# A change to a kernel

A Trainium2 kernel in Tile. Each change is traced through the code before it is run; then its result is given, and at the end why.

## The inputs

From the reference program:

~~~python
D_MODEL = 1024
BATCH = 1
SEQ = 1024
DEPTH = 2
N_META = 16
NORM_EPS = 1e-6
SSM_D_INNER = 2 * D_MODEL
SSM_HEAD_DIM = 64
SSM_HEADS = SSM_D_INNER // SSM_HEAD_DIM
SSM_GROUPS = 4
SSM_HEADS_PER_GROUP = SSM_HEADS // SSM_GROUPS
SSM_STATE = 128
SSM_CONV = 4
SSM_CHUNK = 256
SSM_CONV_DIM = SSM_D_INNER + 2 * SSM_GROUPS * SSM_STATE
SSM_IN_DIM = SSM_D_INNER + SSM_CONV_DIM + SSM_HEADS
SB_HEAD_DIM = 64
SB_HEADS = D_MODEL // SB_HEAD_DIM
SB_WIDTH = SB_HEADS * SB_HEAD_DIM
SB_Q_BLOCK = 128
D_FF = 256 * ((8 * D_MODEL // 3 + 255) // 256)
FFN_CONV = 3
kernel_name = 'hybrid_ssd_stickbreaking_yoco'
_drawn_inputs = setup_inputs
def setup_inputs(seed: int = 0) -> dict:
    key = jax.random.key(seed)
    ks = jax.random.split(key, 32)
    n_a = DEPTH // 2
    n_b = DEPTH - n_a
    f32 = jnp.float32
    def nrm(k, shape, scale):
        return jax.random.normal(k, shape, f32) * scale
    def gain(k, shape):
        return 1.0 + 0.02 * jax.random.normal(k, shape, f32)
    dt0 = jnp.exp(jax.random.uniform(ks[6], (n_a, SSM_HEADS), f32, np.log(1e-3), np.log(1e-1)))
    dt_bias = dt0 + jnp.log(-jnp.expm1(-dt0))
    return {
        'x': jax.random.normal(ks[0], (BATCH, SEQ, D_MODEL), f32),
        'meta_tokens': nrm(ks[1], (N_META, D_MODEL), 1.0),
        'ssd_norm': gain(ks[2], (n_a, D_MODEL)),
        'ssd_w_in': nrm(ks[3], (n_a, D_MODEL, SSM_IN_DIM), D_MODEL ** -0.5),
        'ssd_conv_w': nrm(ks[4], (n_a, SSM_CONV, SSM_CONV_DIM), SSM_CONV ** -0.5),
        'ssd_conv_b': nrm(ks[5], (n_a, SSM_CONV_DIM), 0.02),
        'ssd_dt_bias': dt_bias,
        'ssd_a_log': jnp.log(jax.random.uniform(ks[7], (n_a, SSM_HEADS), f32, 1.0, 16.0)),
        'ssd_d_skip': jax.random.uniform(ks[8], (n_a, SSM_HEADS), f32, 0.5, 1.5),
        'ssd_gate_norm': gain(ks[9], (n_a, SSM_D_INNER)),
        'ssd_w_out': nrm(ks[10], (n_a, SSM_D_INNER, D_MODEL), SSM_D_INNER ** -0.5),
        'kv_norm': gain(ks[11], (D_MODEL,)),
        'w_kv': nrm(ks[12], (D_MODEL, 2 * SB_WIDTH), D_MODEL ** -0.5),
        'sb_norm': gain(ks[13], (n_b, D_MODEL)),
        'sb_w_q': nrm(ks[14], (n_b, D_MODEL, SB_WIDTH), D_MODEL ** -0.5),
        'sb_w_o': nrm(ks[15], (n_b, SB_WIDTH, D_MODEL), SB_WIDTH ** -0.5),
        'ffn_norm': gain(ks[16], (DEPTH, D_MODEL)),
        'ffn_w_up': nrm(ks[17], (DEPTH, D_MODEL, 2 * D_FF), D_MODEL ** -0.5),
        'ffn_conv_w': nrm(ks[18], (DEPTH, FFN_CONV, 2 * D_FF), FFN_CONV ** -0.5),
        'ffn_conv_b': nrm(ks[19], (DEPTH, 2 * D_FF), 0.02),
        'ffn_w_down': nrm(ks[20], (DEPTH, D_FF, D_MODEL), D_FF ** -0.5),
        'final_norm': gain(ks[21], (D_MODEL,)),
    }
def setup_inputs(seed=0):
    import zlib
    import numpy as np
    out = dict(_drawn_inputs(seed))
    spreads = {}
    factors = {'ssd_gate_norm': 3.409,
     'kv_norm': 6.223,
     'sb_norm': 8.0,
     'ffn_norm': 3.678,
     'ffn_conv_b': 3.706,
     'final_norm': 2.754}
    for name, (base, spread) in spreads.items():
        noise = np.random.default_rng([zlib.crc32(name.encode()), seed]).standard_normal(out[name].shape)
        drawn = base * np.exp(spread * noise) if base else spread * noise
        out[name] = jnp.asarray(drawn.astype(out[name].dtype))
    for name, factor in factors.items():
        out[name] = (out[name] * factor).astype(out[name].dtype)
    return out
~~~

## The kernel

This version passes the check below.

~~~python
from contextlib import ExitStack
import concourse.bass as bass
import concourse.tile as tile
from concourse import mybir
from concourse._compat import with_exitstack
F32 = mybir.dt.float32
F32R = mybir.dt.float32r
AF = mybir.ActivationFunctionType
ALU = mybir.AluOpType
P = 128
D = 1024
KD = D // P
META = 16
SEQ = 1024
L = META + SEQ
EPS = 1e-6
CB = 116
CH = [(c * CB, min(CB, L - c * CB)) for c in range(9)]
TT = [(0, 348), (348, 348), (696, 344)]
TW = 352
HALO = 4
GROUPS = 4
GH = 8
HEADS = GROUPS * GH
DI = 2048
ST = 128
FF = 2816
KF = FF // P
PAIRS = 8
SCALE = 0.125
_PAR = {}
_n = 0
for _name, _w in (
    ("ssd_norm", KD), ("ffn_norm0", KD), ("ffn_norm1", KD), ("kv_norm", KD), ("sb_norm", KD),
    ("gate_norm", 16), ("ssd_conv_b", 24), ("ssd_conv_w", 24 * 4),
    ("ffn_conv_b0", 44), ("ffn_conv_b1", 44), ("ffn_conv_w0", 44 * 3), ("ffn_conv_w1", 44 * 3),
):
    _PAR[_name] = (_n, _w)
    _n += _w
NPAR = _n
class Trunk:
    def __init__(self, ctx, tc, a):
        self.tc, self.nc, self.a = tc, tc.nc, a
        nc = self.nc
        self.cp = ctx.enter_context(tc.tile_pool(name="cp", bufs=1))
        self.tp = ctx.enter_context(tc.tile_pool(name="tp", bufs=84))
        self.up = ctx.enter_context(tc.tile_pool(name="up", bufs=8))
        self.wp = ctx.enter_context(tc.tile_pool(name="wp", bufs=3))
        self.mp = ctx.enter_context(tc.tile_pool(name="mp", bufs=2, space=bass.MemoryType.PSUM))
        self.sp = ctx.enter_context(tc.tile_pool(name="sp", bufs=4, space=bass.MemoryType.PSUM))
        self.dp = ctx.enter_context(tc.tile_pool(name="dp", bufs=1, space=bass.MemoryType.DRAM))
        self.n = 0
        self.consts()
    def nm(self, s):
        self.n += 1
        return f"{s}_{self.n}"
    def T(self, s, dt=F32):
        return self.tp.tile([P, TW], dt, tag="T", name=self.nm(s))
    def tmp(self, s):
        return self.up.tile([P, TW], F32, tag="U", name=self.nm(s))
    def mm(self, s="mm"):
        return self.mp.tile([P, 512], F32, tag="mm", name=self.nm(s))
    def sm(self, s="sm"):
        return self.sp.tile([P, 512], F32, tag="sm", name=self.nm(s))
    def lg(self, s="lg"):
        return self.sp.tile([P, 512], F32, tag="lg", name=self.nm(s), bufs=2)
    def small(self, s):
        return self.cp.tile([P, 4], F32, tag=s, name=self.nm(s), bufs=4)
    def par(self, name, i=0, w=1):
        o, _ = _PAR[name]
        return self.params[:, o + i : o + i + w]
    def consts(self):
        nc, cp = self.nc, self.cp
        self.params = cp.tile([P, NPAR], F32, tag="params", name="params")
        nc.gpsimd.dma_start(self.params, self.a["params"])
        self.ident = cp.tile([P, P], F32, tag="ident", name="ident")
        nc.gpsimd.memset(self.ident, 0.0)
        nc.gpsimd.affine_select(out=self.ident, in_=self.ident, compare_op=ALU.not_equal, fill=1.0, base=0,
                                pattern=[[-1, P]], channel_multiplier=1)
        self.mean_d = cp.tile([P, P], F32, tag="mean_d", name="mean_d")
        nc.vector.memset(self.mean_d, 1.0 / D)
        self.mean_g = cp.tile([P, P], F32, tag="mean_g", name="mean_g")
        nc.vector.memset(self.mean_g, GROUPS / DI)
        self.one = cp.tile([P, 1], F32, tag="one", name="one")
        nc.vector.memset(self.one, 1.0)
        self.ones = cp.tile([P, P], F32, tag="ones", name="ones")
        nc.vector.memset(self.ones, 1.0)
        self.zero = cp.tile([P, HALO], F32, tag="zero", name="zero")
        nc.vector.memset(self.zero, 0.0)
        self.past = cp.tile([P, CB], F32, tag="past", name="past")
        nc.gpsimd.memset(self.past, 1.0)
        nc.gpsimd.affine_select(out=self.past, in_=self.past, compare_op=ALU.is_ge, fill=0.0, base=0,
                                pattern=[[1, CB]], channel_multiplier=-1)
    def load_w(self, src, n, gain=None, pool=None, tags=("wh", "wl"), bufs=None):
        nc = self.nc
        pool = pool or self.wp
        w32 = self.wp.tile([P, 1024], F32, tag="w32", name=self.nm("w32"))
        nc.sync.dma_start(w32[:, :n], src)
        if gain is not None:
            v = w32[:, :n].rearrange("p (k c) -> p k c", k=KD)
            g = gain.unsqueeze(2).to_broadcast([P, KD, n // KD])
            nc.gpsimd.tensor_tensor(v, v, g, op=ALU.mult)
        wh = pool.tile([P, 1024], F32R, tag=tags[0], name=self.nm("wh"))
        wl = pool.tile([P, 1024], F32R, tag=tags[1], name=self.nm("wl"))
        nc.scalar.activation(wh[:, :n], w32[:, :n], AF.Copy)
        nc.gpsimd.tensor_tensor(wl[:, :n], w32[:, :n], wh[:, :n].bitcast(F32), op=ALU.subtract)
        return wh, wl
    def mm3(self, out, wh, wl, uh, ul, first, last):
        mm = self.nc.tensor.matmul
        mm(out, wh, uh, start=first, stop=False)
        mm(out, wh, ul, start=False, stop=False)
        mm(out, wl, uh, start=False, stop=last)
    def split(self, t, n, s):
        nc = self.nc
        hi, lo = self.T(s + "h", F32R), self.T(s + "l", F32R)
        nc.scalar.activation(hi[:, :n], t[:, :n], AF.Copy)
        nc.vector.tensor_tensor(lo[:, :n], t[:, :n], hi[:, :n].bitcast(F32), op=ALU.subtract)
        return hi, lo
    def rstd(self, accs, n, mean):
        nc = self.nc
        ps = self.sm("ms")
        for i, acc in enumerate(accs):
            nc.tensor.matmul(ps[:, :n], mean, acc[:, :n], start=i == 0, stop=i == len(accs) - 1)
        y, b = self.tmp("y"), accs[0]
        nc.scalar.activation(y[:, :n], ps[:, :n], AF.Ln)
        nc.scalar.activation(y[:, :n], y[:, :n], AF.Exp, scale=-0.5)
        nc.vector.tensor_tensor(b[:, :n], y[:, :n], y[:, :n], op=ALU.mult)
        nc.vector.tensor_tensor(b[:, :n], b[:, :n], ps[:, :n], op=ALU.mult)
        nc.vector.tensor_scalar(b[:, :n], b[:, :n], -0.5, 1.5, op0=ALU.mult, op1=ALU.add)
        nc.vector.tensor_tensor(y[:, :n], y[:, :n], b[:, :n], op=ALU.mult)
        return y
    def token_rstd(self, ss, m, k, raw=True):
        nc = self.nc
        y, b = self.small("ty"), self.small("tb")
        if raw:
            nc.vector.tensor_scalar(ss[:m, :k], ss[:m, :k], 1.0 / D, EPS, op0=ALU.mult, op1=ALU.add)
        nc.scalar.activation(y[:m, :k], ss[:m, :k], AF.Ln)
        nc.scalar.activation(y[:m, :k], y[:m, :k], AF.Exp, scale=-0.5)
        nc.vector.tensor_tensor(b[:m, :k], y[:m, :k], y[:m, :k], op=ALU.mult)
        nc.vector.tensor_tensor(b[:m, :k], b[:m, :k], ss[:m, :k], op=ALU.mult)
        nc.vector.tensor_scalar(b[:m, :k], b[:m, :k], -0.5, 1.5, op0=ALU.mult, op1=ALU.add)
        nc.vector.tensor_tensor(y[:m, :k], y[:m, :k], b[:m, :k], op=ALU.mult)
        return y
    def square_sum(self, tiles, n, width):
        nc = self.nc
        out = []
        for i, part in enumerate((tiles[:5], tiles[5:])):
            acc = None
            for t in part:
                q = self.tmp("sq")
                nc.scalar.activation(q[:, :n], t[:, :n], AF.Square)
                if acc is None:
                    acc, first = q, i == 0
                elif first:
                    nc.vector.scalar_tensor_tensor(acc[:, :n], acc[:, :n], EPS * width / P, q[:, :n], op0=ALU.add, op1=ALU.add)
                    first = False
                else:
                    (nc.gpsimd if i else nc.vector).tensor_tensor(acc[:, :n], acc[:, :n], q[:, :n], op=ALU.add)
            out.append(acc)
        return out
    def norm(self, h, j, gain, prev, halo=True):
        n = TT[j][1]
        r = self.rstd(self.square_sum([h[k][j] for k in range(KD)], n, D), n, self.mean_d)
        return self.scaled(h, r, j, gain, prev, halo)
    def scaled(self, h, r, j, gain, prev, halo):
        nc = self.nc
        n = TT[j][1]
        out = []
        for k in range(KD):
            u = self.tmp("u")
            g = None
            if k in (2, 4, 6):
                nc.gpsimd.tensor_tensor(u[:, :n], h[k][j][:, :n], r[:, :n], op=ALU.mult)
                g = None if gain is None else self.par(gain, k)
            elif gain is None:
                nc.vector.tensor_tensor(u[:, :n], h[k][j][:, :n], r[:, :n], op=ALU.mult)
            else:
                nc.vector.scalar_tensor_tensor(u[:, :n], h[k][j][:, :n], self.par(gain, k), r[:, :n], op0=ALU.mult, op1=ALU.mult)
            out.append(self.parts(u[:, :n], n, j, g, prev[k] if halo and j else None, halo))
        return out
    def parts(self, u, n, j, g, prev, halo):
        nc = self.nc
        hi, lo = self.T("uh", F32R), self.T("ul", F32R)
        if halo:
            for t, i in ((hi, 0), (lo, 1)):
                src = self.zero if j == 0 else prev[i][:, TT[j - 1][1] : TT[j - 1][1] + HALO].bitcast(F32)
                nc.gpsimd.tensor_copy(t[:, :HALO], src)
        h, l = hi[:, HALO : HALO + n], lo[:, HALO : HALO + n]
        if g is None:
            nc.scalar.activation(h, u, AF.Copy)
            nc.vector.tensor_tensor(l, u, h.bitcast(F32), op=ALU.subtract)
        else:
            nc.scalar.activation(h, u, AF.Copy, scale=g)
            nc.vector.scalar_tensor_tensor(l, u, g, h.bitcast(F32), op0=ALU.mult, op1=ALU.subtract)
        return hi, lo
    def project(self, w, u, j, halo, m=P, kb=KD):
        n = TT[j][1]
        ps = self.mm()
        o, e = HALO - halo, HALO + n
        for k in range(kb):
            hi, lo = u[j][k]
            self.mm3(ps[:m, : halo + n], w[0][:, k * m : k * m + m], w[1][:, k * m : k * m + m], hi[:, o:e], lo[:, o:e], k == 0, k == kb - 1)
        return ps
    def conv(self, ps, out, n, taps, halo, wcol, bcol):
        nc = self.nc
        o = halo - taps + 1
        nc.scalar.activation(out, ps[:, o : o + n], AF.Identity, scale=wcol(0), bias=bcol)
        for i in range(1, taps):
            nc.vector.scalar_tensor_tensor(out, ps[:, o + i : o + i + n], wcol(i), out, op0=ALU.mult, op1=ALU.add)
    def load_x(self, pool):
        nc, a = self.nc, self.a
        ss = self.cp.tile([P, 9], F32, tag="ss0", name="ss0")
        nc.vector.memset(ss, 1.0)
        d = self.dp.tile([KD, P, L], F32, tag="h0_d", name="h0_d")
        h = [[None] * 3 for _ in range(KD)]
        us = []
        for j, (s0, nn) in enumerate(TT):
            xs = []
            for c in range(3 * j, 3 * j + 3):
                t0, n = CH[c]
                xt = pool.tile([P, D], F32, tag="x", name=self.nm("x"), bufs=7)
                if c == 0:
                    nc.gpsimd.dma_start(xt[:META, :], a["meta"])
                    nc.scalar.dma_start(xt[META:n, :], a["x"][: n - META, :])
                else:
                    nc.scalar.dma_start(xt[:n, :], a["x"][t0 - META : t0 - META + n, :])
                junk = pool.tile([P, D], mybir.dt.bfloat16, tag="junk", name=self.nm("junk"), bufs=2)
                nc.scalar.activation(junk[:n, :], xt[:n, :], AF.Square, accum_out=ss[:n, c : c + 1])
                xs.append(xt)
            r = self.token_rstd(ss[:, 3 * j : 3 * j + 3], CB, 3)
            pr = self.sm("r")
            for i in range(3):
                n = CH[3 * j + i][1]
                diag = pool.tile([P, CB], F32, tag="diag", name=self.nm("diag"), bufs=3)
                nc.vector.tensor_scalar(diag[:n, :n], self.ident[:n, :n], r[:n, i : i + 1], None, op0=ALU.mult)
                nc.tensor.matmul(pr[:, i * CB : i * CB + n], self.ones[:n, :], diag[:n, :n], start=True, stop=True)
            rb = self.tmp("r")
            nc.vector.tensor_copy(rb[:, :nn], pr[:, :nn])
            for k in range(KD):
                ps = (self.lg if k % 2 else self.mm)("xT")
                for i in range(3):
                    n = CH[3 * j + i][1]
                    nc.tensor.transpose(ps[:, i * CB : i * CB + n], xs[i][:n, k * P : k * P + P], self.ident[:n, :n])
                h[k][j] = self.T("h")
                if k % 2:
                    nc.scalar.activation(h[k][j][:, :nn], ps[:, :nn], AF.Copy)
                else:
                    nc.vector.tensor_copy(h[k][j][:, :nn], ps[:, :nn])
                nc.gpsimd.dma_start(d[k, :, s0 : s0 + nn], h[k][j][:, :nn])
            us.append(self.scaled(h, rb, j, "ssd_norm", us[-1] if j else None, True))
        return d, us
    def spill(self, tiles, name, js=range(3)):
        d = self.dp.tile([len(tiles), P, L], F32, tag=name, name=name)
        for j in js:
            self.spill_tile(tiles, d, j)
        return d
    def spill_tile(self, tiles, d, j):
        t0, n = TT[j]
        for k in range(len(tiles)):
            self.nc.gpsimd.dma_start(d[k, :, t0 : t0 + n], tiles[k][j][:, :n])
    def fetch(self, d, k, j, s):
        t0, n = TT[j]
        t = self.T(s)
        self.nc.sync.dma_start(t[:, :n], d[k, :, t0 : t0 + n])
        return t
    def accumulate(self, h, f, j, w, ks):
        n = TT[j][1]
        ps = self.mm("acc")
        for i, (wt, (hi, lo)) in enumerate(ks):
            wh, wl = w(i, f)
            self.mm3(ps[:, :n], wh, wl, hi[:, :n], lo[:, :n], i == 0, i == len(ks) - 1)
        self.nc.vector.tensor_tensor(h[f][j][:, :n], h[f][j][:, :n], ps[:, :n], op=ALU.add)
    def dt_path(self, u):
        nc, cp, a = self.nc, self.cp, self.a
        H, C = HEADS, 9 * HEADS
        w = self.load_w(a["w_dt"], KD * H)
        rows = [self.T("rows") for _ in range(3)]
        nc.gpsimd.memset(rows[2][:H, TT[2][1] : 3 * CB], 0.0)
        for j in range(3):
            n = TT[j][1]
            ps = self.project(w, u, j, 0, m=H)
            nc.scalar.activation(rows[j][:H, :n], ps[:H, :n], AF.Identity, bias=self.dtb)
        pv = self.sm("dt")
        for c in range(9):
            nc.tensor.transpose(pv[:CB, c * H : c * H + H], rows[c // 3][:H, (c % 3) * CB : (c % 3) * CB + CB], self.ident[:H, :H])
        self.cols = cp.tile([P, 3, 9, H], F32, tag="cols", name="cols")
        R = slice(0, CB), slice(0, C)
        dt, acs, dte = (self.cols[:CB, i].rearrange("p c h -> p (c h)") for i in range(3))
        e, q, s = (self.tmp("dt")[R] for _ in range(3))
        tt, stt, ts = nc.vector.tensor_tensor, nc.vector.scalar_tensor_tensor, nc.vector.tensor_scalar
        v = pv[R]
        nc.scalar.activation(e, v, AF.Abs)
        nc.scalar.activation(e, e, AF.Exp, scale=-1.0)
        ts(q, e, 2.0, None, op0=ALU.add)
        nc.vector.reciprocal(q, q)
        tt(s, e, q, op=ALU.mult)
        tt(e, s, s, op=ALU.mult)
        ts(q, e, 1.0 / 17.0, None, op0=ALU.mult)
        for c in (15, 13, 11, 9, 7, 5, 3):
            stt(q, q, 1.0 / c, e, op0=ALU.add, op1=ALU.mult)
        stt(q, q, 1.0, s, op0=ALU.add, op1=ALU.mult)
        ts(q, q, 2.0, None, op0=ALU.mult)
        stt(dt, v, 0.0, q, op0=ALU.max, op1=ALU.add)
        nc.gpsimd.affine_select(out=dt, in_=dt, compare_op=ALU.is_ge, fill=0.0, base=L - 1, pattern=[[-CB, 9], [0, H]], channel_multiplier=-1)
        tt(e.rearrange("p (c h) -> p c h", h=H), self.cols[:CB, 0], self.aneg[:CB].unsqueeze(1).to_broadcast([CB, 9, H]), op=ALU.mult)
        pa, pe = self.sm("acs"), self.sm("end")
        nc.tensor.matmul(pa[R], self.past[:CB, :CB], e, start=True, stop=True)
        nc.tensor.matmul(pe[:, :C], self.ones[:CB, :], e, start=True, stop=True)
        nc.vector.tensor_copy(acs, pa[R])
        self.cd = cp.tile([P, 9, H], F32, tag="cd", name="cd")
        nc.scalar.activation(self.cd.rearrange("p c h -> p (c h)"), pe[:, :C], AF.Exp)
        tt(dte, pe[R], acs, op=ALU.subtract)
        nc.scalar.activation(dte, dte, AF.Exp)
        self.acs_d = self.dp.tile([GROUPS, 9, GH, CB], F32, tag="acs_d", name="acs_d")
        self.ea_d = self.dp.tile([GROUPS, 9, GH, CB], F32, tag="ea_d", name="ea_d")
        for j in range(3):
            pr = self.sm("rows")
            for i in range(3):
                nc.tensor.transpose(pr[:H, i * CB : i * CB + CB], self.cols[:CB, 1, 3 * j + i, :], self.ident[:CB, :CB])
            ea = self.T("ea")
            nc.vector.tensor_copy(rows[j][:H, : 3 * CB], pr[:H, : 3 * CB])
            nc.scalar.activation(ea[:H, : 3 * CB], pr[:H, : 3 * CB], AF.Exp)
            for d, t in ((self.acs_d, rows[j]), (self.ea_d, ea)):
                for g in range(GROUPS):
                    nc.sync.dma_start(d[g, 3 * j : 3 * j + 3].rearrange("c h l -> h c l"),
                                      t[GH * g : GH * g + GH, : 3 * CB].rearrange("h (c l) -> h c l", l=CB))
    def in_block(self, u, col, cv):
        nc = self.nc
        w = self.load_w(self.a["w_in"][col // P], D)
        out = []
        for j in range(3):
            n = TT[j][1]
            ps = self.project(w, u, j, HALO)
            t = self.T("xbc")
            self.conv(ps, t[:, :n], n, 4, HALO, lambda i: self.par("ssd_conv_w", cv * 4 + i), self.par("ssd_conv_b", cv))
            nc.scalar.activation(t[:, :n], t[:, :n], AF.Silu)
            out.append(t)
        return out
    def in_group(self, u, g):
        x = [self.in_block(u, DI + (4 * g + q) * P, 4 * g + q) for q in range(4)]
        b = self.in_block(u, 2 * DI + g * P, 16 + g)
        c = self.in_block(u, 2 * DI + (GROUPS + g) * P, 20 + g)
        return x, b, c
    def ssd(self, g, x, bt, ct, pool):
        nc = self.nc
        h0 = GH * g
        tt = nc.vector.tensor_tensor
        state = None
        for c, (t0, n) in enumerate(CH):
            j, o = c // 3, (c % 3) * CB
            e = o + n
            dk = pool.tile([P, 1024], F32, tag="D", name=self.nm("D"))
            dk = dk[:n, : GH * CB].rearrange("p (h l) -> p h l", h=GH)
            nc.sync.dma_start(dk, self.acs_d[g, c].unsqueeze(0).to_broadcast([n, GH, CB]))
            dk = dk[:, :, :n]
            acs = self.cols[:n, 1, c, h0 : h0 + GH]
            nc.gpsimd.tensor_tensor(dk, dk, acs.unsqueeze(2).to_broadcast([n, GH, n]), op=ALU.subtract)
            nc.vector.tensor_scalar(dk, dk, 0.0, None, op0=ALU.min)
            nc.scalar.activation(dk, dk, AF.Exp)
            pcb = self.sm("cb")
            nc.tensor.matmul(pcb[:n, :n], bt[j][:, o:e], ct[j][:, o:e], start=True, stop=True)
            cbm = pool.tile([P, CB], F32, tag="cbm", name=self.nm("cbm"), bufs=2)
            tt(cbm[:n, :n], pcb[:n, :n], self.past[:n, :n], op=ALU.mult)
            tt(dk, dk, cbm[:n, :n].unsqueeze(1).to_broadcast([n, GH, n]), op=ALU.mult)
            if c:
                ce = pool.tile([P, GH * CB], F32, tag="E", name=self.nm("E"), bufs=2)
                ce = ce.rearrange("p (h l) -> p h l", h=GH)
                nc.sync.dma_start(ce, self.ea_d[g, c].unsqueeze(0).to_broadcast([P, GH, CB]))
                ce = ce[:, :, :n]
                nc.gpsimd.tensor_tensor(ce, ce, ct[j][:, o:e].unsqueeze(1).to_broadcast([P, GH, n]), op=ALU.mult)
            px = self.lg("px")
            for q in range(4):
                nc.tensor.transpose(px[:n, q * P : q * P + P], x[q][j][:, o:e], self.ident)
            px = px[:n].rearrange("p (h d) -> p h d", h=GH)
            xdt = pool.tile([P, GH, 64], F32, tag="xdt", name=self.nm("xdt"), bufs=2)
            tt(xdt[:n], px, self.cols[:n, 0, c, h0 : h0 + GH].unsqueeze(2).to_broadcast([n, GH, 64]), op=ALU.mult)
            py = self.sm("y")
            for i in range(GH):
                q, r = i // 2, 64 * (i % 2)
                y = py[r : r + 64, q * CB : q * CB + n]
                nc.tensor.matmul(y, xdt[:n, i, :], dk[:, i, :], start=True, stop=c == 0)
                if c:
                    nc.tensor.matmul(y, state[:, i, :], ce[:, i, :], start=False, stop=True)
            if c < 8:
                xde = pool.tile([P, GH, 64], F32, tag="xde", name=self.nm("xde"), bufs=2)
                nc.gpsimd.tensor_tensor(xde[:n], xdt[:n], self.cols[:n, 2, c, h0 : h0 + GH].unsqueeze(2).to_broadcast([n, GH, 64]), op=ALU.mult)
                pb = self.sm("pb")
                nc.tensor.transpose(pb[:n, :P], bt[j][:, o:e], self.ident)
                bk = pool.tile([P, P], F32, tag="bk", name=self.nm("bk"), bufs=2)
                nc.scalar.activation(bk[:n], pb[:n, :P], AF.Copy)
                ps = self.lg("S")
                nc.tensor.matmul(ps, bk[:n], xde[:n].rearrange("p h d -> p (h d)"), start=True, stop=True)
                new = pool.tile([P, GH, 64], F32, tag="state", name=self.nm("state"), bufs=2)
                psv = ps.rearrange("p (h d) -> p h d", h=GH)
                if c == 0:
                    nc.scalar.activation(new, psv, AF.Copy)
                else:
                    nc.gpsimd.tensor_tensor(new, state, self.cd[:, c, h0 : h0 + GH].unsqueeze(2).to_broadcast([P, GH, 64]), op=ALU.mult)
                    tt(new, new, psv, op=ALU.add)
                state = new
            for q in range(4):
                nc.vector.scalar_tensor_tensor(x[q][j][:, o:e], x[q][j][:, o:e], self.dskip[:, 4 * g + q : 4 * g + q + 1],
                                               py[:, q * CB : q * CB + n], op0=ALU.mult, op1=ALU.add)
    def gate(self, u, g, x):
        nc = self.nc
        tt = nc.vector.tensor_tensor
        acc = [None] * 3
        for q in range(4):
            w = self.load_w(self.a["w_in"][4 * g + q], D)
            for j in range(3):
                n = TT[j][1]
                ps = self.project(w, u, j, 0)
                z = self.tmp("z")
                nc.scalar.activation(z[:, :n], ps[:, :n], AF.Silu)
                xq = x[q][j]
                tt(xq[:, :n], xq[:, :n], z[:, :n], op=ALU.mult)
                nc.scalar.activation(z[:, :n], xq[:, :n], AF.Square)
                if q == 0:
                    acc[j] = z
                elif q == 1:
                    nc.vector.scalar_tensor_tensor(acc[j][:, :n], acc[j][:, :n], EPS * (DI // GROUPS) / P, z[:, :n], op0=ALU.add, op1=ALU.add)
                else:
                    tt(acc[j][:, :n], acc[j][:, :n], z[:, :n], op=ALU.add)
        for j in range(3):
            n = TT[j][1]
            r = self.rstd([acc[j]], n, self.mean_g)
            for q in range(4):
                nc.vector.scalar_tensor_tensor(x[q][j][:, :n], x[q][j][:, :n], self.par("gate_norm", 4 * g + q), r[:, :n], op0=ALU.mult, op1=ALU.mult)
    def mixer(self, pool, fpool):
        nc, cp, a = self.nc, self.cp, self.a
        self.dtb = cp.tile([HEADS, 1], F32, tag="dtb", name="dtb")
        nc.gpsimd.dma_start(self.dtb, a["dt_bias"])
        self.aneg = cp.tile([P, HEADS], F32, tag="aneg", name="aneg")
        nc.gpsimd.dma_start(self.aneg, a["a_log"].to_broadcast([P, HEADS]))
        nc.scalar.activation(self.aneg, self.aneg, AF.Exp)
        nc.vector.tensor_scalar(self.aneg, self.aneg, -1.0, None, op0=ALU.mult)
        self.dskip = cp.tile([P, 16], F32, tag="dskip", name="dskip")
        for i in range(2):
            nc.gpsimd.dma_start(self.dskip[64 * i : 64 * i + 64, :], a["d_skip"][i].unsqueeze(0).to_broadcast([64, 16]))
        with self.tc.tile_pool(name="start", bufs=3) as pool:
            hd, u = self.load_x(pool)
        self.dt_path(u)
        with self.tc.tile_pool(name="ssd", bufs=3) as pool:
            ys, yd = [None] * 4, [None] * 4
            xbc = self.in_group(u, 0)
            for g in range(GROUPS):
                self.ssd(g, *xbc, pool)
                ys[g] = xbc[0]
                if g < 3:
                    xbc = self.in_group(u, g + 1)
                self.gate(u, g, ys[g])
                if g < 2:
                    yd[g] = self.spill(ys[g], f"y{g}_d")
        return hd, ys, yd
    def out_proj(self, hd, ys, yd, fpool):
        a = self.a
        h = [[None] * 3 for _ in range(KD)]
        for g in range(3):
            ops = [[None] * 4 for _ in range(3)]
            for j in range(3):
                for q in range(4):
                    t = self.fetch(yd[g], q, j, "y") if yd[g] is not None else ys[g][q][j]
                    ops[j][q] = self.split(t, TT[j][1], "y")
            for f in range(KD):
                w = self.load_w(a["w_out_f"][g, f], 4 * P)
                for j in range(3):
                    if g == 0:
                        h[f][j] = self.fetch(hd, f, j, "h")
                    self.accumulate(h, f, j, lambda i, f: (w[0][:, i * P : i * P + P], w[1][:, i * P : i * P + P]),
                                    [(None, ops[j][q]) for q in range(4)])
        ops = [[self.split(ys[3][q][j], TT[j][1], "y") for q in range(4)] for j in range(3)]
        ws = [self.load_wd(a["w_out"][12 + i], fpool if i else None) for i in range(4)]
        u = []
        for j in range(3):
            for f in range(KD):
                self.accumulate(h, f, j, lambda i, f: (ws[i][0][:, f * P : f * P + P], ws[i][1][:, f * P : f * P + P]),
                                [(None, ops[j][i]) for i in range(4)])
            u.append(self.norm(h, j, "ffn_norm0", u[-1] if j else None))
        return h, u
    def load_wd(self, src, fpool):
        return self.load_w(src, D, pool=fpool, tags=("wdh", "wdl") if fpool else ("wh", "wl"))
    def ffn(self, layer, h, u, fpool, after):
        nc, a = self.nc, self.a
        cw, cb = f"ffn_conv_w{layer}", f"ffn_conv_b{layer}"
        res = []
        for s in [(i, i + 1) for i in range(0, KF - 4, 2)] + [tuple(range(KF - 4, KF))]:
            gv = []
            for b in s:
                wg = self.load_w(a["w_up"][layer, b], D)
                wv = self.load_w(a["w_up"][layer, KF + b], D)
                tiles = []
                for j in range(3):
                    n = TT[j][1]
                    pg = self.project(wg, u, j, 2)
                    tg = self.tmp("g")
                    self.conv(pg, tg[:, :n], n, 3, 2, lambda i: self.par(cw, b * 3 + i), self.par(cb, b))
                    nc.scalar.activation(tg[:, :n], tg[:, :n], AF.Silu)
                    pv = self.project(wv, u, j, 2)
                    tv = self.tmp("v")
                    self.conv(pv, tv[:, :n], n, 3, 2, lambda i: self.par(cw, (KF + b) * 3 + i), self.par(cb, KF + b))
                    nc.vector.tensor_tensor(tg[:, :n], tg[:, :n], tv[:, :n], op=ALU.mult)
                    hi = self.T("gh", F32R)
                    lo = self.T("gl", F32R) if b >= KF - 2 else fpool.tile([P, TW], F32R, tag="gl", name=self.nm("gl"), bufs=8)
                    nc.scalar.activation(hi[:, :n], tg[:, :n], AF.Copy)
                    nc.vector.tensor_tensor(lo[:, :n], tg[:, :n], hi[:, :n].bitcast(F32), op=ALU.subtract)
                    tiles.append((hi, lo))
                gv.append(tiles)
            ws = [self.load_wd(a["w_down"][layer, b], fpool if i < 3 else None) for i, b in enumerate(s)]
            for j in range(3):
                for f in range(KD):
                    self.accumulate(h, f, j, lambda i, f: (ws[i][0][:, f * P : f * P + P], ws[i][1][:, f * P : f * P + P]),
                                    [(None, t[j]) for t in gv])
                if s[-1] == KF - 1:
                    res.append(after(j, res))
        return res
    def qkv(self, u, p, pool, res):
        nc, a = self.nc, self.a
        sub = ALU.subtract
        kv = self.par("kv_norm", 0, KD)
        w = self.load_w(a["w_kv"][p], D, gain=kv)
        ks = [[], []]
        for j in range(3):
            n = TT[j][1]
            ps = self.project(w, u, j, 0)
            for i in range(2):
                t = self.T("k", F32R)
                r, s = slice(64 * i, 64 * i + 64), slice(64 - 64 * i, 128 - 64 * i)
                nc.scalar.activation(t[r, :n], ps[r, :n], AF.Copy)
                nc.vector.tensor_tensor(t[s, :n], ps[r, :n], t[r, :n].bitcast(F32), op=sub)
                ks[i].append(t)
            yield 1
        w = self.load_w(a["w_q"][p], D, gain=self.par("sb_norm", 0, KD))
        q = []
        for j in range(3):
            n = TT[j][1]
            ps = self.project(w, u, j, 0)
            t = self.T("q")
            nc.scalar.activation(t[:, :n], ps[:, :n], AF.Copy)
            q.append(t)
            yield 1
        w = self.load_w(a["w_kv"][PAIRS + p], D, gain=kv)
        v = pool.tile([P, 9, P], F32, tag="v", name=self.nm("v"), bufs=2)
        for j in range(3):
            n = TT[j][1]
            ps = self.project(w, u, j, 0)
            t = self.tmp("v")
            nc.vector.tensor_copy(t[:, :n], ps[:, :n])
            pv = self.sm("pv")
            for i in range(3):
                c = 3 * j + i
                m = CH[c][1]
                nc.tensor.transpose(pv[:m, i * P : i * P + P], t[:, i * CB : i * CB + m], self.ident)
            if j < 2:
                nc.vector.tensor_copy(v[:CB, 3 * j : 3 * j + 3].rearrange("p c d -> p (c d)"), pv[:CB, : 3 * P])
            else:
                nc.vector.tensor_copy(v[:CB, 6:8].rearrange("p c d -> p (c d)"), pv[:CB, : 2 * P])
                nc.vector.tensor_copy(v[: CH[8][1], 8], pv[: CH[8][1], 2 * P : 3 * P])
            yield 1
        res.append((ks, q, v))
    def attend(self, p, ks, q, v, pool, od):
        nc = self.nc
        tt = nc.vector.tensor_tensor
        qd = o = None
        for i, (t0, nt) in enumerate(CH):
            j, c0 = i // 3, (i % 3) * CB
            S = t0 + nt
            if i % 3 == 0:
                o = self.T("o")
                qd = self.stack(q[j], TT[j][1])
            po = self.sm("po")
            prev = [None, None]
            for jj in range(j, -1, -1):
                s0 = TT[jj][0]
                m = min(TT[jj][1], S - s0)
                blocks = range(3 * jj, min(3 * jj + 3, i + 1))
                wt = []
                for a in range(2):
                    ps = self.lg()
                    for x in range(2):
                        nc.tensor.matmul(ps[:nt, :m], qd[a][x][:, c0 : c0 + nt], ks[a][jj][:, :m], start=x == 0, stop=x == 1)
                    kp = pool.tile([P, TW], F32, tag="kp", name=self.nm("kp"), bufs=7)
                    bt = pool.tile([P, TW], F32, tag="bt", name=self.nm("bt"), bufs=7)
                    nc.scalar.activation(kp[:nt, :m], ps[:nt, :m], AF.Sigmoid, scale=-SCALE)
                    nc.scalar.activation(bt[:nt, :m], ps[:nt, :m], AF.Sigmoid, scale=SCALE)
                    if jj == j:
                        for t, fill in ((kp, 1.0), (bt, 0.0)):
                            nc.gpsimd.affine_select(out=t[:nt, c0 : c0 + nt], in_=t[:nt, c0 : c0 + nt], compare_op=ALU.is_gt, fill=fill,
                                                    base=0, pattern=[[-1, nt]], channel_multiplier=1)
                        nc.gpsimd.memset(kp[:nt, m : m + 1], 1.0)
                        init = 1.0
                    else:
                        nc.gpsimd.tensor_copy(kp[:nt, m : m + 1], prev[a][:nt, 0:1])
                        init = prev[a][:nt, 0:1]
                    rev = kp[:nt, :m][:, ::-1]
                    nc.vector.tensor_tensor_scan(rev, rev, self.one[:nt].to_broadcast([nt, m]), init, ALU.mult, ALU.mult)
                    tt(bt[:nt, :m], bt[:nt, :m], kp[:nt, 1 : m + 1], op=ALU.mult)
                    prev[a] = kp
                    pt = self.sm("wT")
                    for x, c in enumerate(blocks):
                        ns = CH[c][1]
                        nc.tensor.transpose(pt[:ns, x * CB : x * CB + nt], bt[:nt, x * CB : x * CB + ns], self.ident[:nt, :nt])
                    t = pool.tile([P, 3, CB], F32, tag="wt", name=self.nm("wt"), bufs=4)
                    spans = [(0, len(blocks), CB)] if CH[blocks[-1]][1] == CB else [(0, 2, CB), (2, 3, CH[8][1])]
                    for x, y, ns in spans:
                        src = pt[:ns, : 3 * CB].rearrange("p (c t) -> p c t", t=CB)[:, x:y, :nt]
                        if a:
                            nc.vector.tensor_copy(t[:ns, x:y, :nt], src)
                        else:
                            nc.scalar.activation(t[:ns, x:y, :nt], src, AF.Copy)
                    wt.append(t)
                for x, c in enumerate(blocks):
                    ns = CH[c][1]
                    for a in range(2):
                        nc.tensor.matmul(po[64 * a : 64 * a + 64, :nt], v[:ns, c, 64 * a : 64 * a + 64], wt[a][:ns, x, :nt],
                                         start=jj == j and x == 0, stop=jj == 0 and c == blocks[-1])
                yield m
            nc.scalar.activation(o[:, c0 : c0 + nt], po[:, :nt], AF.Copy)
            if i % 3 == 2:
                nc.gpsimd.dma_start(od[p, :, TT[j][0] : S], o[:, : TT[j][1]])
    def stack(self, q, n):
        nc = self.nc
        out = []
        for a in range(2):
            r = slice(64 * a, 64 * a + 64)
            hi, lo = self.T("qh", F32R), self.T("ql", F32R)
            for h in (slice(0, 64), slice(64, 128)):
                nc.scalar.activation(hi[h, :n], q[r, :n], AF.Copy)
            for h in (slice(0, 64), slice(64, 128)):
                nc.vector.tensor_tensor(lo[h, :n], q[r, :n], hi[r, :n].bitcast(F32), op=ALU.subtract)
            out.append((hi, lo))
        return out
    def attention(self, u, pool):
        od = self.dp.tile([PAIRS, P, L], F32, tag="o_d", name="o_d")
        nxt = []
        for _ in self.qkv(u, 0, pool, nxt):
            pass
        for p in range(PAIRS):
            cur, nxt = nxt[0], []
            other = self.qkv(u, p + 1, pool, nxt) if p + 1 < PAIRS else iter(())
            done, given = 0, 0
            for work in self.attend(p, *cur, pool, od):
                done += work
                while given < 9 * done / 5220 and next(other, None) is not None:
                    given += 1
            for _ in other:
                pass
        return od
    def o_proj(self, hd, od):
        a = self.a
        h = [[None] * 3 for _ in range(KD)]
        ops = [[None] * PAIRS for _ in range(3)]
        first = PAIRS - 2
        def operand(p, j):
            ops[j][p] = self.split(self.fetch(od, p, j, "o"), TT[j][1], "o")
        for p in range(first):
            for j in range(3):
                operand(p, j)
        for f in range(KD):
            w = self.load_w(a["w_o_f"][f], first * P)
            for j in range(3):
                h[f][j] = self.fetch(hd, f, j, "h")
                self.accumulate(h, f, j, lambda i, f: (w[0][:, i * P : i * P + P], w[1][:, i * P : i * P + P]),
                                [(None, ops[j][p]) for p in range(first)])
        for p in range(first, PAIRS):
            for j in range(3):
                operand(p, j)
        ws = [self.load_w(a["w_o"][first + i], D) for i in range(2)]
        u = []
        for j in range(3):
            for f in range(KD):
                self.accumulate(h, f, j, lambda i, f: (ws[i][0][:, f * P : f * P + P], ws[i][1][:, f * P : f * P + P]),
                                [(None, ops[j][first + i]) for i in range(2)])
            u.append(self.norm(h, j, "ffn_norm1", u[-1] if j else None))
        return h, u
    def finish(self, h, j):
        nc, out = self.nc, self.a["out"]
        if j == 0:
            self.gfin = self.wp.tile([P, D], F32, tag="w32", name="gfin")
            nc.sync.dma_start(self.gfin, self.a["final_norm"].to_broadcast([P, D]))
        n = TT[j][1]
        accs = self.square_sum([h[k][j] for k in range(KD)], n, D)
        pss, ss = self.sm("fs"), self.small("fs")
        for i in range(3):
            m = CH[3 * j + i][1]
            for x, acc in enumerate(accs):
                nc.tensor.matmul(pss[:m, i : i + 1], acc[:, i * CB : i * CB + m], self.mean_d[:, 0:1], start=x == 0, stop=x == 1)
        if CH[3 * j + 2][1] < CB:
            nc.vector.memset(ss, 1.0)
            nc.vector.tensor_copy(ss[:CB, 0:2], pss[:CB, 0:2])
            nc.vector.tensor_copy(ss[: CH[8][1], 2:3], pss[: CH[8][1], 2:3])
        else:
            nc.vector.tensor_copy(ss[:CB, 0:3], pss[:CB, 0:3])
        r = self.token_rstd(ss, CB, 3, False)
        for i in range(3):
            c = 3 * j + i
            t0, m = CH[c]
            y = self.wp.tile([P, D], F32, tag="w32", name=self.nm("y"))
            for b in range(2):
                w = slice(512 * b, 512 * b + 512)
                p = (self.lg if b else self.sm)("fin")
                for k in range(4):
                    nc.tensor.transpose(p[:m, k * P : k * P + P], h[4 * b + k][j][:, i * CB : i * CB + m], self.ident)
                if b and i < 2:
                    nc.scalar.activation(y[:m, w], p[:m], AF.Copy, scale=r[:m, i : i + 1])
                    nc.gpsimd.tensor_tensor(y[:m, w], y[:m, w], self.gfin[:m, w], op=ALU.mult)
                else:
                    nc.vector.scalar_tensor_tensor(y[:m, w], p[:m], r[:m, i : i + 1], self.gfin[:m, w], op0=ALU.mult, op1=ALU.mult)
            s = META if c == 0 else 0
            nc.sync.dma_start(out[t0 + s - META : t0 + m - META, :], y[s:m, :])
    def run(self):
        tc = self.tc
        hd, ys, yd = self.mixer(None, None)
        with tc.tile_pool(name="ff0", bufs=3) as fpool:
            h, u = self.out_proj(hd, ys, yd, fpool)
            h1 = self.dp.tile([KD, P, L], F32, tag="h1_d", name="h1_d")
            def to_attention(j, res):
                u = self.norm(h, j, None, None, halo=False)
                self.spill_tile(h, h1, j)
                return u
            u = self.ffn(0, h, u, fpool, to_attention)
        with tc.tile_pool(name="att", bufs=2) as pool:
            od = self.attention(u, pool)
        with tc.tile_pool(name="ff1", bufs=3) as fpool:
            h, u = self.o_proj(h1, od)
            self.ffn(1, h, u, fpool, lambda j, res: self.finish(h, j))
@with_exitstack
def trunk_kernel(ctx: ExitStack, tc: tile.TileContext, a):
    Trunk(ctx, tc, a).run()
def _layout(i):
    import numpy as np
    def cols(v):
        return np.ascontiguousarray(v.reshape(-1, P).T)
    def conv(w):
        return np.ascontiguousarray(w.reshape(w.shape[0], -1, P).transpose(2, 1, 0)).reshape(P, -1)
    def blocks(w):
        k, f = w.shape
        return np.ascontiguousarray(w.reshape(k // P, P, f // P, P).transpose(2, 1, 0, 3)).reshape(f // P, P, -1)
    w_in = i["ssd_w_in"][0]
    w_out = i["ssd_w_out"][0]
    w_o = i["sb_w_o"][0]
    params = np.concatenate([
        cols(i["ssd_norm"][0]), cols(i["ffn_norm"][0]), cols(i["ffn_norm"][1]), cols(i["kv_norm"]), cols(i["sb_norm"][0]),
        cols(i["ssd_gate_norm"][0]), cols(i["ssd_conv_b"][0]), conv(i["ssd_conv_w"][0]),
        cols(i["ffn_conv_b"][0]), cols(i["ffn_conv_b"][1]), conv(i["ffn_conv_w"][0]), conv(i["ffn_conv_w"][1]),
    ], axis=1)
    c = np.ascontiguousarray
    return {
        "x": c(i["x"][0]),
        "meta": c(i["meta_tokens"]),
        "params": c(params),
        "w_in": blocks(w_in[:, : w_in.shape[1] - HEADS]),
        "w_dt": c(w_in[:, -HEADS:].reshape(KD, P, HEADS).transpose(1, 0, 2)).reshape(P, -1),
        "dt_bias": c(i["ssd_dt_bias"][0][:, None]),
        "a_log": c(i["ssd_a_log"]),
        "d_skip": c(i["ssd_d_skip"][0].reshape(16, 2).T),
        "w_out_f": c(w_out[: 12 * P].reshape(3, 4, P, KD, P).transpose(0, 3, 2, 1, 4)).reshape(3, KD, P, -1),
        "w_out": c(w_out.reshape(16, P, D)),
        "final_norm": c(i["final_norm"][None, :]),
        "w_kv": blocks(i["w_kv"]),
        "w_q": blocks(i["sb_w_q"][0]),
        "w_o_f": c(w_o[: 6 * P].reshape(6, P, KD, P).transpose(2, 1, 0, 3)).reshape(KD, P, -1),
        "w_o": c(w_o.reshape(8, P, D)),
        "w_up": c(np.stack([blocks(i["ffn_w_up"][0]), blocks(i["ffn_w_up"][1])])),
        "w_down": c(i["ffn_w_down"].reshape(2, KF, P, D)),
    }
def kernel(**inputs):
    import numpy as np
    import concourse.bacc as bacc
    from concourse.bass_utils import run_bass_kernel_spmd
    arrays = _layout({k: np.asarray(v) for k, v in inputs.items()})
    nc = bacc.Bacc("TRN2", target_bir_lowering=False, num_devices=1)
    a = {k: nc.dram_tensor(f"in_{k}", v.shape, mybir.dt.from_np(v.dtype), kind="ExternalInput").ap() for k, v in arrays.items()}
    a["out"] = nc.dram_tensor("out_0", (SEQ, D), F32, kind="ExternalOutput").ap()
    with tile.TileContext(nc, schedule_with_timeline_sim=True) as tc:
        trunk_kernel(tc, a)
    r = run_bass_kernel_spmd(nc, [{f"in_{k}": v for k, v in arrays.items()}], core_ids=[0])
    return r.results[0]["out_0"].reshape(1, SEQ, D)
~~~

## The check

Each version is built for the chip and then run in the instruction-level simulator with its race detector on. The run must end, and the outputs must be finite and agree with the reference within bounds. A version can fail by a data race, a semaphore race, a deadlock, NaN or inf, wrong values, a read of memory that it has not written, or a refusal by the build. The simulator fills memory that was never written with NaN and refuses most reads of bytes that still belong to an earlier tile. Tile gives a tile its slot at its first write; tiles of one tag take their slots in the order in which the code first writes them, while other ready work may be reordered; a deadlock over slots is found when the kernel is built.

## Change 1, to the kernel above

~~~diff
--- before.py
+++ after.py
@@ -46,8 +46,8 @@
         self.tp = ctx.enter_context(tc.tile_pool(name="tp", bufs=84))
         self.up = ctx.enter_context(tc.tile_pool(name="up", bufs=8))
         self.wp = ctx.enter_context(tc.tile_pool(name="wp", bufs=3))
-        self.mp = ctx.enter_context(tc.tile_pool(name="mp", bufs=2, space=bass.MemoryType.PSUM))
-        self.sp = ctx.enter_context(tc.tile_pool(name="sp", bufs=4, space=bass.MemoryType.PSUM))
+        self.mp = ctx.enter_context(tc.tile_pool(name="mp", bufs=3, space=bass.MemoryType.PSUM))
+        self.sp = ctx.enter_context(tc.tile_pool(name="sp", bufs=3, space=bass.MemoryType.PSUM))
         self.dp = ctx.enter_context(tc.tile_pool(name="dp", bufs=1, space=bass.MemoryType.DRAM))
         self.n = 0
         self.consts()
@@ -73,7 +73,7 @@
         nc, cp = self.nc, self.cp
         self.params = cp.tile([P, NPAR], F32, tag="params", name="params")
         nc.gpsimd.dma_start(self.params, self.a["params"])
-        self.ident = cp.tile([P, P], F32, tag="ident", name="ident")
+        self.ident = cp.tile([P, P], F32, tag="id_ent", name="ident")
         nc.gpsimd.memset(self.ident, 0.0)
         nc.gpsimd.affine_select(out=self.ident, in_=self.ident, compare_op=ALU.not_equal, fill=1.0, base=0,
                                 pattern=[[-1, P]], channel_multiplier=1)
@@ -94,14 +94,14 @@
     def load_w(self, src, n, gain=None, pool=None, tags=("wh", "wl"), bufs=None):
         nc = self.nc
         pool = pool or self.wp
-        w32 = self.wp.tile([P, 1024], F32, tag="w32", name=self.nm("w32"))
+        w32 = self.wp.tile([P, 1056], F32, tag="w32", name=self.nm("w32"))
         nc.sync.dma_start(w32[:, :n], src)
         if gain is not None:
             v = w32[:, :n].rearrange("p (k c) -> p k c", k=KD)
             g = gain.unsqueeze(2).to_broadcast([P, KD, n // KD])
             nc.gpsimd.tensor_tensor(v, v, g, op=ALU.mult)
-        wh = pool.tile([P, 1024], F32R, tag=tags[0], name=self.nm("wh"))
-        wl = pool.tile([P, 1024], F32R, tag=tags[1], name=self.nm("wl"))
+        wh = pool.tile([P, 1056], F32R, tag=tags[0], name=self.nm("wh"))
+        wl = pool.tile([P, 1056], F32R, tag=tags[1], name=self.nm("wl"))
         nc.scalar.activation(wh[:, :n], w32[:, :n], AF.Copy)
         nc.gpsimd.tensor_tensor(wl[:, :n], w32[:, :n], wh[:, :n].bitcast(F32), op=ALU.subtract)
         return wh, wl
@@ -218,14 +218,14 @@
             xs = []
             for c in range(3 * j, 3 * j + 3):
                 t0, n = CH[c]
-                xt = pool.tile([P, D], F32, tag="x", name=self.nm("x"), bufs=7)
+                xt = pool.tile([P, 1056], F32, tag="x", name=self.nm("x"), bufs=7)
                 if c == 0:
-                    nc.gpsimd.dma_start(xt[:META, :], a["meta"])
-                    nc.scalar.dma_start(xt[META:n, :], a["x"][: n - META, :])
+                    nc.gpsimd.dma_start(xt[:META, :D], a["meta"])
+                    nc.scalar.dma_start(xt[META:n, :D], a["x"][: n - META, :])
                 else:
-                    nc.scalar.dma_start(xt[:n, :], a["x"][t0 - META : t0 - META + n, :])
-                junk = pool.tile([P, D], mybir.dt.bfloat16, tag="junk", name=self.nm("junk"), bufs=2)
-                nc.scalar.activation(junk[:n, :], xt[:n, :], AF.Square, accum_out=ss[:n, c : c + 1])
+                    nc.scalar.dma_start(xt[:n, :D], a["x"][t0 - META : t0 - META + n, :])
+                junk = pool.tile([P, 1056], mybir.dt.bfloat16, tag="junk", name=self.nm("junk"), bufs=2)
+                nc.scalar.activation(junk[:n, :D], xt[:n, :D], AF.Square, accum_out=ss[:n, c : c + 1])
                 xs.append(xt)
             r = self.token_rstd(ss[:, 3 * j : 3 * j + 3], CB, 3)
             pr = self.sm("r")
@@ -349,7 +349,7 @@
         for c, (t0, n) in enumerate(CH):
             j, o = c // 3, (c % 3) * CB
             e = o + n
-            dk = pool.tile([P, 1024], F32, tag="D", name=self.nm("D"))
+            dk = pool.tile([P, 1056], F32, tag="D", name=self.nm("D"))
             dk = dk[:n, : GH * CB].rearrange("p (h l) -> p h l", h=GH)
             nc.sync.dma_start(dk, self.acs_d[g, c].unsqueeze(0).to_broadcast([n, GH, CB]))
             dk = dk[:, :, :n]
@@ -363,8 +363,8 @@
             tt(cbm[:n, :n], pcb[:n, :n], self.past[:n, :n], op=ALU.mult)
             tt(dk, dk, cbm[:n, :n].unsqueeze(1).to_broadcast([n, GH, n]), op=ALU.mult)
             if c:
-                ce = pool.tile([P, GH * CB], F32, tag="E", name=self.nm("E"), bufs=2)
-                ce = ce.rearrange("p (h l) -> p h l", h=GH)
+                ce = pool.tile([P, 1056], F32, tag="E", name=self.nm("E"), bufs=2)
+                ce = ce[:, : GH * CB].rearrange("p (h l) -> p h l", h=GH)
                 nc.sync.dma_start(ce, self.ea_d[g, c].unsqueeze(0).to_broadcast([P, GH, CB]))
                 ce = ce[:, :, :n]
                 nc.gpsimd.tensor_tensor(ce, ce, ct[j][:, o:e].unsqueeze(1).to_broadcast([P, GH, n]), op=ALU.mult)
@@ -578,8 +578,8 @@
                     ps = self.lg()
                     for x in range(2):
                         nc.tensor.matmul(ps[:nt, :m], qd[a][x][:, c0 : c0 + nt], ks[a][jj][:, :m], start=x == 0, stop=x == 1)
-                    kp = pool.tile([P, TW], F32, tag="kp", name=self.nm("kp"), bufs=7)
-                    bt = pool.tile([P, TW], F32, tag="bt", name=self.nm("bt"), bufs=7)
+                    kp = pool.tile([P, TW], F32, tag="kp", name=self.nm("kp"), bufs=6)
+                    bt = pool.tile([P, TW], F32, tag="bt", name=self.nm("bt"), bufs=6)
                     nc.scalar.activation(kp[:nt, :m], ps[:nt, :m], AF.Sigmoid, scale=-SCALE)
                     nc.scalar.activation(bt[:nt, :m], ps[:nt, :m], AF.Sigmoid, scale=SCALE)
                     if jj == j:
@@ -675,8 +675,8 @@
     def finish(self, h, j):
         nc, out = self.nc, self.a["out"]
         if j == 0:
-            self.gfin = self.wp.tile([P, D], F32, tag="w32", name="gfin")
-            nc.sync.dma_start(self.gfin, self.a["final_norm"].to_broadcast([P, D]))
+            self.gfin = self.wp.tile([P, 1056], F32, tag="w32", name="gfin")
+            nc.sync.dma_start(self.gfin[:, :D], self.a["final_norm"].to_broadcast([P, D]))
         n = TT[j][1]
         accs = self.square_sum([h[k][j] for k in range(KD)], n, D)
         pss, ss = self.sm("fs"), self.small("fs")
@@ -694,7 +694,7 @@
         for i in range(3):
             c = 3 * j + i
             t0, m = CH[c]
-            y = self.wp.tile([P, D], F32, tag="w32", name=self.nm("y"))
+            y = self.wp.tile([P, 1056], F32, tag="w32", name=self.nm("y"))
             for b in range(2):
                 w = slice(512 * b, 512 * b + 512)
                 p = (self.lg if b else self.sm)("fin")
@@ -706,7 +706,7 @@
                 else:
                     nc.vector.scalar_tensor_tensor(y[:m, w], p[:m], r[:m, i : i + 1], self.gfin[:m, w], op0=ALU.mult, op1=ALU.mult)
             s = META if c == 0 else 0
-            nc.sync.dma_start(out[t0 + s - META : t0 + m - META, :], y[s:m, :])
+            nc.sync.dma_start(out[t0 + s - META : t0 + m - META, :], y[s:m, :D])
     def run(self):
         tc = self.tc
         hd, ys, yd = self.mixer(None, None)
~~~

### Trace

1. The hunks in order.
 - `mp` goes from `bufs=2` to 3 and `sp` from 4 to 3: PSUM tags `mm`, `sm`, `lg`.
 - The tag of `self.ident` becomes `id_ent`, in pool `cp`.
 - In `load_w`, `w32`, `wh` and `wl` go from 1024 to 1056 columns. The latter two may come from another pool under `wdh`/`wdl`.
 - In `load_x`, `xt` and `junk` become 1056 wide, with accesses cut to `:D`.
 - In `ssd`, `dk` becomes 1056 wide, and `ce` goes from 928 to 1056, sliced to `GH * CB`.
 - In `attend`, `kp` and `bt` go from `bufs=7` to 6.
 - In `finish`, `gfin` and `y` (tag `w32`) become 1056 wide, with the DMAs cut to `:D`.

2. PSUM banks. `mm` takes 3 slots and `sm` takes 3. `lg` keeps its own `bufs=2`. Each tile is `[P, 512]` F32, 2048 bytes, one bank. That is 3 + 3 + 2 = 8, against 2 + 4 + 2 = 8 before, and the Trainium skill's PSUM page gives 8 banks per partition. This fits exactly.

3. Can three `sm` slots deadlock?
 - `dt_path` holds `pv` until `stt(dt, v, ...)`, then allocates `pa` and `pe`. Those two are released by `tt(dte, pe[R], acs, ...)` and the copies before it, and the three `rows` tiles follow one at a time.
 - In `ssd` the order is `pcb`, `py`, `pb` per chunk. `pcb` ends at the `cbm` multiply. `pb` ends at the `bk` copy, which does not depend on `py`'s release. `py` ends at the final `scalar_tensor_tensor`.
 - In `attend`, `po` stays live for a whole chunk while `pt` is made once per `a`, and the interleaved `qkv` adds `pv`. Each `pt` ends at its copy into `t`, and `pv` ends at its copies into `v`; neither waits for `po`'s release. With `po` in one slot, two remain for the rest.
 - In `finish`, `pss` is copied to `ss` before the `fin` tiles need slots.
 No circular wait appears.

4. Can six `kp` or `bt` slots deadlock? For chunk 8 the visits are `jj` = 2, 1, 0, each with two heads. At `jj` = 1, `prev[0]` and `prev[1]` hold two tiles of `jj` = 2. The new `kp` for `a` = 0 reads `prev[0][:nt, 0:1]` and then replaces it. At most three or four tiles are needed at once, so six suffice. `bt` ends at its transposes. No cycle there.

5. The `id_ent` tag. `cp` has `bufs=1`, and no other tile uses `id_ent`. Reads go through the `self.ident` handle. The name change has no effect.

6. Shapes in the widened tiles.
 - `w32[:, :n]` uses n = 1024, 768, 512 or 256, all inside 1056. The gain view has n = 1024, 8 × 128.
 - `xt` is written on `:D` and read at `k * P : k * P + P`, at most column 1024. No unwritten column is read. `junk[:n, :D]` matches `xt[:n, :D]`.
 - `ce[:, : GH * CB]` is 928 columns, rearranged to 8 × 116 as before.
 - `gfin[:m, w]` and `y[:m, w]` reach column 1024, and `y[s:m, :D]` matches the 1024-column output row.
 No unwritten or out-of-bounds read follows.

7. Does SBUF still hold everything? The Trainium skill's SBUF page gives 224 KiB per partition, less 16 KiB of descriptor scratch: 229376 − 16384 = 212992 bytes. Small tiles are rounded up to 32 bytes.
 - `cp`: `NPAR` = 40 + 16 + 24 + 96 + 88 + 264 = 528 columns, 2112 bytes. Four 128-column constants make 2048. `one` 32, `zero` 32, `past` 480. `ty`, `tb` and `fs`, four slots of 32 each, make 384. `ss0` 64, `cols` 3456, `cd` 1152, `dtb` 32, `aneg` 128, `dskip` 64. Sum 9984.
 - `tp`: 84 × 1408 = 118272.
 - `up`: 8 × 1408 = 11264.
 - `wp`: three tags of three slots at 4224 bytes, 38016 (36864 before).
 The persistent sum is 177536 bytes, against 176384 before. For the phase pools 35456 bytes remain.

8. Phase pools one at a time.
 - `start`: `x` 7 × 4224 = 29568, `junk` 2 × 2112 = 4224, `diag` 3 × 480 = 1440. Sum 35232, leaving 224 bytes.
 - `ssd`: `D` 12672, `cbm` 960, `E` 8448, `xdt` 4096, `xde` 4096, `bk` 1024, `state` 4096. Sum 35392, leaving 64 bytes.
 - `att`: `kp` and `bt` 12 × 1408 = 16896, `v` 2 × 4608 = 9216, `wt` 4 × 1408 = 5632. Sum 31744, which fits.
 - `ff0`: `gl` has `bufs=8`, 8 × 1408 = 11264. `load_wd` passes `fpool` with `tags=("wdh", "wdl")`, and `load_w` makes `pool.tile([P, 1056], F32R, tag=tags[0], ...)`. The pool is opened with `bufs=3`, so 2 × 3 × 4224 = 25344. Sum 36608, which exceeds 35456 by 1152 bytes.
 - `ff1` has the same tags, through `ffn(1, ...)`: 36608 again.

9. Is the excess an artefact of rounding or of a misread limit? Before the change `ff0` took 11264 + 6 × 4096 = 35840, a total of 212224, which is 768 bytes below 212992 and consistent with the earlier version building. The change adds 128 bytes to nine `wp` slots and six `fpool` slots: 15 × 128 = 1920, giving 214144. Dropping all rounding saves 308 bytes in `cp`, leaving 213836, still 844 over. The two `kp`/`bt` slots given back belong to `att`, which is not open together with `ff0`, so they do not pay for it. `ys` and the others live in `tp`, already counted.

10. Could `wdh`/`wdl` go unused? `out_proj` calls `self.load_wd(a["w_out"][12 + i], fpool if i else None)`, so i = 1, 2, 3 use `ff0`. `ffn` calls it with `fpool if i < 3`. `gl` is created for every b below `KF - 2`. All three tags are present in the pool at once, so the sum stands.

11. Weighing. PSUM, slot order, the new tag and the sliced accesses close. The space sum for `ff0` does not: about 214144 bytes are wanted against 212992, and no schedule changes that. It is met during the build, ahead of any simulated access. The remaining doubt is only whether the usable limit is exactly 208 KiB. The forecast is a refusal for lack of SBUF space at pool `ff0`.

Verdict before the run: the build refuses it (chance of passing: 5 in 100).

### Result

The version was refused by the build.

~~~text
ValueError: Not enough space for pool "ssd" with 34.5625 kb per partition, max_allocated=0 in MemoryType.SB. There was 34.46875 kb per partition left
  Pool allocated at kernel.py:443
  line 775, in kernel: trunk_kernel(tc, a)
~~~

## Trying a fix

Pool `ssd` asks for 34.5625 kb, 35392 bytes, as step 8 counted, but the message leaves 34.46875 kb, 35296, which is 160 fewer than step 7's 35456. The overrun is 96 bytes, so the build stops here before `ff0`. Widening `wh` and `wl` in `load_w` adds 768 bytes to `wp`, which stays open throughout, and another 768 to `wdh`/`wdl`. With 35296 left, `ff0` and `ff1` would each want 36608, 1312 too many. A repair has to return 96 bytes to `ssd` and 1312 to both feed-forward pools. Trimming `dk` or `ce` would cure only `ssd`. Those two lines serve all three pools, and no access passes column 1024, so their width goes back; every other widened tile stays.

~~~diff
--- before.py
+++ after.py
@@ -101,6 +101,6 @@
             g = gain.unsqueeze(2).to_broadcast([P, KD, n // KD])
             nc.gpsimd.tensor_tensor(v, v, g, op=ALU.mult)
-        wh = pool.tile([P, 1056], F32R, tag=tags[0], name=self.nm("wh"))
-        wl = pool.tile([P, 1056], F32R, tag=tags[1], name=self.nm("wl"))
+        wh = pool.tile([P, 1024], F32R, tag=tags[0], name=self.nm("wh"))
+        wl = pool.tile([P, 1024], F32R, tag=tags[1], name=self.nm("wl"))
         nc.scalar.activation(wh[:, :n], w32[:, :n], AF.Copy)
         nc.gpsimd.tensor_tensor(wl[:, :n], w32[:, :n], wh[:, :n].bitcast(F32), op=ALU.subtract)
~~~

`wp` returns 768 bytes, so 36064 remain for a phase pool. `start` wants 35232, `ssd` 35392, `att` 31744, and `ff0` and `ff1` 35840 each; the tightest leaves 224. The operands read at most 1024 columns. What remains open is the order of slots with three `sm` banks and six `kp`/`bt` slots, which the space refusal could have hidden. Steps 3 and 4 give no circular wait there, so a pass is likely. Chance of passing: 92 in 100.

The patched version passed the check.

The pass confirms that `wh` and `wl` at 1024 columns let every pool fit, and that three `sm` banks and six `kp`/`bt` slots run; a chip run was not made. The patch cures the fault. It gives up the widening of those two tiles and keeps the rest of the change. The 1312-byte excess in `ff0` and `ff1` is arithmetic: no run of change 1 reached those pools without the patch.

## Why change 1 failed

The rule comes from the message: a phase pool must fit in what the pools still open leave, at the point where it is opened. Before the change `ssd` wanted 33984 bytes of 36448, with `ce` at 928 columns and `dk`, `w32`, `wh` and `wl` at 1024. Widening took from both sides. Pool `start` opens first and still fits, so `ssd` is the first to fail.

On a chip. The build refuses this version, so no program exists and nothing reaches a chip.

The trace in hindsight. The forecast was right, but by a wrong pool: it blamed `ff0`, while `ssd` is opened earlier and fails.

Step 8 computed the deciding need, 35392, correctly. Step 7's "35456 bytes remain" is false: 35296 do; the printed tiles do not account for the 160 bytes. Step 8's "leaving 64 bytes" is therefore a shortage of 96, "leaving 224 bytes" is 64, and "exceeds 35456 by 1152" is 1312 over 35296. Step 9's "768 bytes below" becomes 608, and "844 over" becomes 1004. Step 11's "refusal for lack of SBUF space at pool `ff0`" should name `ssd`.

The patched version keeps the three `sm` slots and the six `kp`/`bt` slots and passes, so the conclusions of steps 3 and 4, that no slots deadlock, hold for it.

To carry over. When a change widens tiles in a pool that stays open or in phase pools, hold each phase pool, in the order in which they are opened, against what the pools still open leave. Treat a small counted margin as undecided, since bytes that the printed tiles do not show, 160 of them here, may take it.
